# A change to a kernel

A Trainium2 kernel in Tile. Each change is traced through the code before it is run; then its result is given, and at the end why.

## The inputs

From the reference program:

~~~python
D_MODEL = 2048
BATCH = 1
SEQ = 512
DEPTH = 1
CHUNK = 64
Q_BLOCK = 128
EPS = 1e-6
ROPE_THETA = 10000.0
M_HEADS = 4
M_DV = D_MODEL // 2 // M_HEADS
M_DQK = M_DV // 2
M_CONV = 4
GATE_CAP = 15.0
M_WIDTH = M_HEADS * M_DV
A_HEADS = 8
A_DH = D_MODEL // 2 // A_HEADS // 2
A_DV = 2 * A_DH
A_WIDTH = A_HEADS * A_DV
D_FF = -(-8 * D_MODEL // (3 * 256)) * 256
N_MQK = M_HEADS * M_DQK
IN_SIZES = (N_MQK, N_MQK, M_WIDTH, M_WIDTH, M_HEADS, M_HEADS,
            2 * A_HEADS * A_DH, 2 * A_HEADS * A_DH, A_WIDTH)
N_IN = sum(IN_SIZES)
kernel_name = "hybrid_mlstm_diffattn_block"
_drawn_inputs = setup_inputs
def setup_inputs(seed: int = 0) -> dict:
    key = jax.random.key(seed)
    ks = jax.random.split(key, 20)
    f32 = jnp.float32
    def nrm(k, shape, s):
        return s * jax.random.normal(k, shape, f32)
    return {
        "x": nrm(ks[0], (BATCH, SEQ, D_MODEL), 1.0),
        "norm1_g": 1.0 + nrm(ks[1], (DEPTH, D_MODEL), 0.02),
        "w_in": nrm(ks[2], (DEPTH, D_MODEL, N_IN), D_MODEL ** -0.5),
        "conv_w": nrm(ks[3], (DEPTH, M_CONV, 2 * N_MQK), M_CONV ** -0.5),
        "conv_b": nrm(ks[4], (DEPTH, 2 * N_MQK), 0.02),
        "b_igate": nrm(ks[5], (DEPTH, M_HEADS), 0.1),
        "b_fgate": jnp.linspace(3.0, 6.0, M_HEADS, dtype=f32)[None, :] + nrm(ks[6], (DEPTH, M_HEADS), 0.1),
        "mnorm_g": 1.0 + nrm(ks[7], (DEPTH, M_HEADS, M_DV), 0.02),
        "lambda_q1": nrm(ks[8], (DEPTH, A_DH), 0.1),
        "lambda_k1": nrm(ks[9], (DEPTH, A_DH), 0.1),
        "lambda_q2": nrm(ks[10], (DEPTH, A_DH), 0.1),
        "lambda_k2": nrm(ks[11], (DEPTH, A_DH), 0.1),
        "subln_g": 1.0 + nrm(ks[12], (DEPTH, A_DV), 0.02),
        "w_out": nrm(ks[13], (DEPTH, M_WIDTH + A_WIDTH, D_MODEL), (M_WIDTH + A_WIDTH) ** -0.5),
        "norm2_g": 1.0 + nrm(ks[14], (DEPTH, D_MODEL), 0.02),
        "w_gate": nrm(ks[15], (DEPTH, D_MODEL, D_FF), D_MODEL ** -0.5),
        "w_up": nrm(ks[16], (DEPTH, D_MODEL, D_FF), D_MODEL ** -0.5),
        "w_down": nrm(ks[17], (DEPTH, D_FF, D_MODEL), D_FF ** -0.5),
        "final_g": 1.0 + nrm(ks[18], (D_MODEL,), 0.02),
    }
def setup_inputs(seed=0):
    import zlib
    import numpy as np
    out = dict(_drawn_inputs(seed))
    spreads = {}
    factors = {'conv_b': 8.0,
     'b_igate': 64.0,
     'mnorm_g': 89.601,
     'lambda_k1': 8.0,
     'lambda_q2': 8.0,
     'subln_g': 65.441,
     'norm2_g': 12.471,
     'final_g': 22.878}
    for name, (base, spread) in spreads.items():
        noise = np.random.default_rng([zlib.crc32(name.encode()), seed]).standard_normal(out[name].shape)
        drawn = base * np.exp(spread * noise) if base else spread * noise
        out[name] = __import__('jax').numpy.asarray(drawn.astype(out[name].dtype))
    for name, factor in factors.items():
        out[name] = (out[name] * factor).astype(out[name].dtype)
    return out
~~~

## The kernel

This version passes the check below. Parts that the changes do not touch are left out, as marked.

~~~python
import math
from contextlib import ExitStack
from functools import partial
from itertools import chain
import concourse.bass as bass
import concourse.tile as tile
from concourse import mybir
F32 = mybir.dt.float32
F32R = mybir.dt.float32r
AF = mybir.ActivationFunctionType
ALU = mybir.AluOpType
AX = mybir.AxisListType
S = 512
D = 2048
KT = D // 128
NFB = 5632 // 256
NWARM = 9
NSP = 4
CHUNKS = [4, 2]
EPS = 1e-6
CAP = 15.0
LAM_INIT = 0.8 - 0.6 * math.exp(0.0)
PACK = [("g2", 16), ("mg", 8), ("sg", 1), ("cw", 32), ("cb", 8), ("bg", 8),
        ("lam", 256), ("ident", 128), ("tri", 128), ("ones", 128)]
PACK_N = sum(n for _, n in PACK)
def build(nc, tc, ctx, a, out):
    def pool(name, bufs, **kw):
        return ctx.enter_context(tc.tile_pool(name=name, bufs=bufs, **kw))
    cp = pool("const", 1)
    pc = pool("small", 2)
    pa = pool("pa", 32)
    pW = pool("pw", 3)
    PS = bass.MemoryType.PSUM
    def banks_of(*pools):
        st = ExitStack()
        return st, [st.enter_context(tc.tile_pool(name=n, bufs=b, space=PS, reuse_waits="tile")) for n, b in pools]
    psum = list(banks_of(("acc", 4), ("aux", 4)))
    dram = pool("dr", 1, space=bass.MemoryType.DRAM)
    def stage(*pools):
        st = ExitStack()
        return st, [st.enter_context(tc.tile_pool(name=n, bufs=b, reuse_waits="tile")) for n, b in pools]
    early, (pT, pS) = stage(("pt", 10), ("ps", 35))
    uid = [0]
    def nm(p):
        uid[0] += 1
        return f"{p}_{uid[0]}"
    def tA():
        return pa.tile([128, 512], F32R, tag="A", name=nm("A"))
    def tS(dt=F32):
        return pS.tile([128, 516], dt, tag="S", name=nm("S"))
    def tT(dt=F32):
        return pT.tile([128, 512], dt, tag="T", name=nm("T"))
    def tacc():
        return psum[1][0].tile([128, 512], F32, tag="acc", name=nm("acc"))
    def taux():
        return psum[1][1].tile([128, 512], F32, tag="aux", name=nm("aux"))
    def tc_(n, p=128, name="c"):
        return cp.tile([p, n], F32, tag=nm("t" + name), name=nm(name))
    def tsm(n, p=128, tag="sm"):
        return pc.tile([p, n], F32, tag=tag, name=nm(tag), bufs=1 if n > 64 else 6 if n == 1 else 2)
    junk = tc_(512, name="junk")
    V, SC, G, PE = nc.vector, nc.scalar, nc.gpsimd, nc.tensor
# ... lines 63 to 74 left out
    def split(hi, lo, src, scale=None):
        if scale is None:
            SC.copy(hi, src)
            V.tensor_tensor(lo, src, hi.bitcast(F32), ALU.subtract)
        else:
            SC.activation(hi, src, AF.Copy, scale=scale)
            V.scalar_tensor_tensor(lo, src, scale, hi.bitcast(F32), ALU.mult, ALU.subtract)
    seq, issued, used, limit = [], [], [0], [0]
    LA = 2
    def issue():
        src, n = seq[len(issued)]
        raw = pW.tile([128, 1024], F32, tag="raw", name=nm("raw"), bufs=7)
        hi = pW.tile([128, 1024], F32R, tag="whi", name=nm("whi"))
        lo = pW.tile([128, 1024], F32R, tag="wlo", name=nm("wlo"))
        parts = 1 if issued else 2
        m = n // parts
        for p in range(parts):
            cs = slice(p * m, p * m + m)
            nc.sync.dma_start(raw[:, cs], src[:, cs])
            split(hi[:, cs], lo[:, cs], raw[:, cs])
            if not issued and p == 0:
                load_x((1,))
        issued.append((hi, lo))
    def granule():
        i = used[0]
        used[0] += 1
        while len(issued) <= min(i + LA, limit[0] - 1):
            issue()
        g = issued[i]
        issued[i] = None
        return g
    queue = []
    def fill(gen, steps, slots):
        queue.append([gen, steps / slots, 0.0])
    now = [0]
    def slot():
        now[0] += 1
        if queue:
            f = queue[0]
            f[2] += f[1]
            while f[2] >= 1.0 - 1e-9:
                f[2] -= 1.0
                if next(f[0], StopIteration) is StopIteration:
                    queue.pop(0)
                    break
    def drain():
        while queue:
            for _ in queue[0][0]:
                pass
            queue.pop(0)
    def three(acc, lh, ll, rh, rl, first, last):
        PE.matmul(acc, lh, rh, start=first, stop=False)
        PE.matmul(acc, lh, rl, start=False, stop=False)
        PE.matmul(acc, ll, rh, start=False, stop=last)
    def proj_tok(ng, n, xh, xl, evac, at=None):
        accs = [tacc() for _ in range(4)]
        for g in range(ng):
            if at is not None:
                at(g)
            wh, wl = granule()
            for tt in range(4):
# ... lines 136 to 143 left out
                slot()
    def proj_feat(xh, xl, banks, done):
        for g in range(4):
            wh, wl = granule()
            for f in range(2):
                for j in range(4):
                    k = 4 * g + j
                    cs = slice(j * 256 + f * 128, j * 256 + f * 128 + 128)
                    first, last = k == 0, k == 15
                    PE.matmul(banks[f], wh[:, cs], xh[k], start=first, stop=False)
                    PE.matmul(banks[f], wh[:, cs], xl[k], start=False, stop=False)
                    PE.matmul(banks[f], wl[:, cs], xh[k], start=False, stop=last)
                    if j % 2 == 1:
                        if last:
# ... lines 158 to 172 left out
    def row_broadcast(dst, col):
        ps = taux()
        for tt in range(4):
            b = tsm(128, tag="rb")
            V.tensor_scalar(b, ones, col[:, tt:tt + 1], None, ALU.mult)
            PE.matmul(ps[:, tt * 128:tt * 128 + 128], b, ident, start=True, stop=True)
        SC.copy(dst, ps)
    xh, xl, xrs = [None] * KT, [None] * KT, [None] * KT
    ssum = tS()[:, :512]
    def load_x(kts):
        for kt in kts:
            xr = tS()[:, :512]
            nc.sync.dma_start(xr, a["xT"][kt])
            xh[kt], xl[kt] = tA(), tA()
            split(xh[kt], xl[kt], xr, scale=g1[:, kt:kt + 1])
            xrs[kt] = xr
    def squares(kts):
        for kt in kts:
            if kt == 0:
                SC.activation(ssum, xrs[kt], AF.Square)
            else:
                sq = tT()
                SC.activation(sq, xrs[kt], AF.Square)
                V.tensor_tensor(ssum, ssum, sq, ALU.add)
    neglam = tc_(1, name="neglam")
    sg8 = tc_(1, name="sg8")
    def scalars():
        lm = tsm(128, tag="lm")
        V.tensor_tensor(lm[:, 0:64], c["lam"][:, 0:64], c["lam"][:, 64:128], ALU.mult)
        V.tensor_tensor(lm[:, 64:128], c["lam"][:, 128:192], c["lam"][:, 192:256], ALU.mult)
        ls = tsm(2, tag="ls")
        V.tensor_reduce(ls, lm.rearrange("p (a d) -> p a d", a=2), AX.X, ALU.add)
        le = tsm(2, tag="le")
        SC.activation(le, ls, AF.Exp)
        V.tensor_tensor(neglam, le[:, 1:2], le[:, 0:1], ALU.subtract)
        V.tensor_scalar(neglam, neglam, -LAM_INIT, None, ALU.add)
        V.tensor_scalar(sg8, c["sg"], 1.0 - LAM_INIT, None, ALU.mult)
# ... lines 210 to 213 left out
    def stats1():
        ps = taux()
        for tt in range(4):
            PE.matmul(ps[:, tt:tt + 1], ssum[:, tt * 128:tt * 128 + 128], ones[:, 0:1], start=True, stop=True)
        var = tsm(4, tag="var")
        V.tensor_scalar(var, ps[:, 0:4], 1.0 / D, EPS, ALU.mult, ALU.add)
        rsqrt(rstd, var, 4)
        V.tensor_scalar(hrstd, rstd, 0.5, None, ALU.mult)
        row_broadcast(bc1, rstd)
        for i in range(2):
            nc.sync.dma_start(rot[i], a["rot"][i])
            V.tensor_tensor(rot[i], rot[i], bc1, ALU.mult)
    def rope(acc):
        xs, r = tT(), tT()
        for b in range(4):
            o = b ^ 1
            SC.copy(xs[b * 32:b * 32 + 32, :], acc[o * 32:o * 32 + 32, :])
        V.tensor_tensor(r, acc, rot[0], ALU.mult)
        V.tensor_tensor(xs, xs, rot[1], ALU.mult)
        V.tensor_tensor(r, r, xs, ALU.add)
        return r
    C = (slice(0, 64), slice(64, 128))
    def queries(acc):
        r = rope(acc)
        res = []
        for i in range(2):
            t = tS(F32R)[:, :512]
            SC.copy(t[C[i], :], r[C[i], :])
            V.tensor_tensor(t[C[1 - i], :], r[C[i], :], t[C[i], :].bitcast(F32), ALU.subtract)
            res.append(t)
        return res
    def keys(acc):
        r = rope(acc)
        his, los = [], []
        for i in range(2):
            t, l = tS(F32R)[:, :512], tS(F32R)[:, :512]
            SC.copy(t[C[i], :], r[C[i], :])
            G.tensor_copy(t[C[1 - i], :], t[C[i], :])
            V.tensor_tensor(l[C[i], :], r[C[i], :], t[C[i], :].bitcast(F32), ALU.subtract)
            G.tensor_copy(l[C[1 - i], :], l[C[i], :])
            his.append(t)
            los.append(l)
        return his + los
    def av_proj(at=None):
        res = []
        def evac(tt, acc):
            t = tS()
            SC.activation(t[:, :512], acc, AF.Copy, scale=rstd[:, tt:tt + 1])
            res.append(t)
        proj_tok(8, 512, xh, xl, evac, at)
        return res
# ... lines 265 to 267 left out
    def attention():
# ... lines 269 to 298 left out
        def turn(i):
            qt = i % 4
            w = qt * 128 + 128
            e = E.pop(i)[0]
            pt = taux()
            for k in range(qt + 1):
                PE.transpose(pt[:, k * 128:k * 128 + 128], e[:, k * 128:k * 128 + 128], ident)
            aT[i] = tT()
            SC.copy(aT[i][:, :w], pt[:, :w])
        def values(i):
            h, qt = divmod(i, 4)
            w = qt * 128 + 128
            if qt == 0:
                po[h] = taux()
            t = aT.pop(i)
            hs = slice(h % 4 * 128, h % 4 * 128 + 128)
            for k in range(qt + 1):
# ... lines 316 to 318 left out
            if qt == 3:
                ot = tS()
                SC.copy(ot[:, :512], po.pop(h))
                ots.append(ot)
        def factors(g):
            cs = slice(g * 16, g * 16 + 16)
            var = tsm(16, tag="var16")
            V.tensor_tensor(var, ss[:, cs], r0[:, cs], ALU.mult)
            V.tensor_tensor(var, var, r0[:, cs], ALU.mult)
            V.tensor_scalar(var, var, 1.0 / 128, EPS, ALU.mult, ALU.add)
            sc = tsm(16, tag="sc16")
            rsqrt(sc, var, 16)
            V.tensor_tensor(r0[:, cs], sc, r0[:, cs], ALU.mult)
        def normed(h):
            on = tT()
            V.tensor_tensor(on.rearrange("p (a d) -> p a d", a=4), ots[h][:, :512].rearrange("p (a d) -> p a d", a=4),
                            r0[:, h * 4:h * 4 + 4].unsqueeze(2).broadcast_to([128, 4, 128]), ALU.mult)
            ots[h] = None
            return on
        def out(on):
            ps = taux()
            for qt in range(4):
                qs = slice(qt * 128, qt * 128 + 128)
                PE.transpose(ps[:, qs], on[:, qs], ident)
            hf = tS()
            SC.activation(hf[:, :512], ps, AF.Copy, scale=sg8)
            haf.append(hf)
        on = {}
        for i in range(41):
# ... lines 348 to 350 left out
            for g in range(2):
                h = i - g * 16 - 21
                if 0 <= h < 4:
                    out(on.pop(g * 4 + h))
                if 0 <= h + 1 < 4:
                    on[g * 4 + h + 1] = normed(g * 4 + h + 1)
# ... lines 357 to 394 left out
    ps = taux()
# ... lines 396 to 399 left out
    for h in range(8):
        banks = [tacc(), tacc()]
        qk = []
        proj_feat(xh, xl, banks, lambda f: qk.append((queries, keys)[f](banks[f])))
        heads.append((now[0], qk))
    mvh = [[None, None] for _ in range(4)]
    mvl = [[None, None] for _ in range(4)]
    gsb = tc_(32, name="gsb")
    def mv_tiles(tt, pr):
        if mvh[tt][pr] is None:
            for m, x in ((mvh, 1.0), (mvl, 0.0)):
                m[tt][pr] = tS(F32R)[:, :516].rearrange("p (a d) -> p a d", a=2)
                SC.activation(m[tt][pr][:, :, 256:258], ones[:, 0:4].rearrange("p (a d) -> p a d", a=2), AF.Copy, scale=x)
        return mvh[tt][pr], mvl[tt][pr]
# ... lines 414 to 430 left out
    def gates():
# ... lines 432 to 438 left out
        cr = tsm(16, tag="gc")
        V.scalar_tensor_tensor(cr, u1, -1.0, e, ALU.add, ALU.subtract)
        ru = tsm(16, tag="gr")
        V.reciprocal(ru, u1)
        V.tensor_tensor(cr, cr, ru, ALU.mult)
        lf = tsm(16, tag="glf")
        SC.activation(lf, u1, AF.Ln)
        V.tensor_tensor(lf, cr, lf, ALU.subtract)
        yield
        ps = taux()
        PE.matmul(ps[:, 0:16], tri, lf, start=True, stop=True)
        PE.matmul(ps[:, 16:32], ones, lf, start=True, stop=True)
        F = tc_(32, name="F")
# ... lines 452 to 454 left out
        V.scalar_tensor_tensor(u.rearrange("p (t g) -> p t g", g=4), thv[:, :, 0:4], CAP,
                               F[:, 0:16].rearrange("p (t g) -> p t g", g=4), ALU.mult, ALU.subtract)
        yield
        ps = taux()
# ... lines 459 to 461 left out
        M = tsm(128, p=16, tag="Mr")
# ... lines 463 to 466 left out
        ps = taux()
# ... lines 468 to 480 left out
        md = dram.tile([16, 128], F32, name="md")
# ... lines 482 to 484 left out
        ps = taux()
# ... lines 486 to 523 left out
    def mlstm(h, q, k):
# ... lines 525 to 527 left out
        mbv = mb.rearrange("p (i t) -> p i t", i=4)
        nc.sync.dma_start(mbv, src)
        mmv = mm.rearrange("p (i t) -> p i t", i=4)
        G.affine_select(mmv, mbv, pattern=[[0, 4], [1, 128]], compare_op=ALU.is_ge, fill=1e30, base=0,
                        channel_multiplier=-1)
        for _ in range(6):
            yield
        n = [tS(), tS()]
        for p in range(2):
            P = {}
            for j2 in range(p + 1):
                s = taux()
                for J in (2 * j2, 2 * j2 + 1):
                    ks = slice(J * 128, J * 128 + 128)
                    qr = slice(p * 256, p * 256 + 256)
                    three(s[:, J % 2 * 256:J % 2 * 256 + 256], k[0][:, ks], k[1][:, ks], q[0][:, qr], q[1][:, qr],
                          True, True)
                d, hi, lo = tT(), tT(F32R), tT(F32R)
                for J in (2 * j2, 2 * j2 + 1):
                    for I in (2 * p, 2 * p + 1):
                        if I >= J:
                            b = (J * 4 + I) * 4 + h
                            o = J % 2 * 256 + I % 2 * 128
                            SC.activation(d[:, o:o + 128], (mmv if I == J else mbv)[:, I, :], AF.Exp,
                                          scale=-1.0, bias=gt["bias"][:, b:b + 1])
                            P[J, I] = hi[:, o:o + 128], lo[:, o:o + 128]
                for cs in (slice(0, 512),) if j2 < p else (slice(0, 256), slice(384, 512)):
                    V.scalar_tensor_tensor(d[:, cs], s[:, cs], qs, d[:, cs], ALU.mult, ALU.mult)
                    split(hi[:, cs], lo[:, cs], d[:, cs])
                yield
            yield
            for I in (2 * p, 2 * p + 1):
                ps = taux()
                for J in range(I + 1):
                    three(ps[:, 0:258], *P[J, I], mvh[J][h // 2][:, h % 2, :], mvl[J][h // 2][:, h % 2, :],
                          J == 0, J == I)
                i = I * 4 + h
                dn = tsm(1, tag="dn")
                V.tensor_copy(dn, ps[:, 256:257])
                V.scalar_tensor_tensor(dn, dn, -1.0, dn, ALU.mult, ALU.max)
                V.tensor_tensor(rr[:, i:i + 1], dn, gt["clamp"][:, i:i + 1], ALU.max)
                SC.activation(junk[:, :256], ps[:, 0:256], AF.Square, accum_out=mss[:, i:i + 1])
                SC.copy(n[I // 2][:, (I % 2) * 256:(I % 2) * 256 + 256], ps[:, 0:256])
                yield
        num.append(n)
    for h in range(4):
        banks = [tacc(), tacc()]
        qk = []
        proj_feat(xh, xl, banks, lambda f: qk.append(conv(banks[f], 2 * h + f)))
        drain()
        fill(mlstm(h, *qk), 15, 15.5 if h < 3 else 24)
    msc = tc_(16, name="msc")
    def mnorm():
        V.reciprocal(rr, rr)
        var = tsm(16, tag="var16")
        V.tensor_tensor(var, mss, rr, ALU.mult)
        V.tensor_tensor(var, var, rr, ALU.mult)
        V.tensor_scalar(var, var, 1.0 / 256, EPS, ALU.mult, ALU.add)
        rsqrt(msc, var, 16)
        V.tensor_tensor(msc, msc, rr, ALU.mult)
        V.tensor_scalar(msc, msc, 0.5, None, ALU.mult)
    hmT = []
    def mo_proj(ch):
        hm = []
        def evac(tt, acc):
            t = tS()
            SC.activation(t[:, :512], acc, AF.Tanh, scale=hrstd[:, tt:tt + 1])
            for hh in range(2):
                h = 2 * ch + hh
                cs = slice(hh * 256, hh * 256 + 256)
                V.tensor_scalar(t[:, cs], t[:, cs], 1.0, msc[:, tt * 4 + h:tt * 4 + h + 1], ALU.add, ALU.mult)
                V.tensor_tensor(t[:, cs], t[:, cs], num[h][tt // 2][:, (tt % 2) * 256:(tt % 2) * 256 + 256], ALU.mult)
            hm.append(t)
        def at(g):
            if ch == 0 and g == 6:
                drain()
                mnorm()
        proj_tok(8, 512, xh, xl, evac, at)
        return hm
    def hm_split(ch, hm):
        for j in range(4):
            ps = taux()
            for tt in range(4):
                PE.transpose(ps[:, tt * 128:tt * 128 + 128], hm[tt][:, j * 128:j * 128 + 128], ident)
            hi, lo = tA(), tA()
            split(hi, lo, ps, scale=c["mg"][:, ch * 4 + j:ch * 4 + j + 1])
            hmT.append((hi, lo))
            yield
    hm0 = mo_proj(0)
    def ha_split():
        for hf in haf:
            hi, lo = tA(), tA()
            split(hi, lo, hf[:, :512])
            haT.append((hi, lo))
            yield
    fill(chain(hm_split(0, hm0), ha_split()), 12, 28)
    hm1 = mo_proj(1)
    drain()
    fill(hm_split(1, hm1), 4, 14)
    x1d = dram.tile([4, 4, 128, 512], F32, name="x1d")
    ss2 = tc_(16, name="ss2")
    late = []
    h2 = [{} for _ in range(4)]
    class Rows:
        def __init__(self, i):
            self.i = i
        def __getitem__(self, k):
            return (haT + hmT)[k][self.i]
    def tX(dt=F32):
        return late[1].tile([128, 512], dt, tag="x", name=nm("x"), bufs=12)
    def tH(n):
        if n < 2:
            return late[2].tile([128, 512], F32R, tag="h", name=nm("h"), bufs=28)
        return tA()
    def h2_sums(n, xs, ms):
        v = xs.rearrange("p (m j t c) -> p m j t c", m=2, j=2, t=2)
        X = lambda j, t: v[:, ms, j - 1, t - 1, :]
        def put(name, src):
            if name not in h2[n]:
                h2[n][name] = tH(n), tH(n)
            hi, lo = (t.rearrange("p (m c) -> p m c", m=2)[:, ms] for t in h2[n][name])
            split(hi, lo, src)
        def tmp():
            return tX().rearrange("p (m c) -> p m c", m=2)[:, ms]
        put("X11", X(1, 1))
        T1, T2 = tmp(), tmp()
        V.tensor_tensor(T1, X(1, 2), X(1, 1), ALU.subtract)
        V.tensor_tensor(T2, X(2, 2), T1, ALU.subtract)
        put("T2", T2)
        yield
        V.tensor_tensor(X(1, 2), X(2, 2), X(1, 2), ALU.subtract)
        put("T3", X(1, 2))
        put("T1", T1)
        put("X21", X(2, 1))
        yield
        V.tensor_tensor(X(2, 1), X(2, 1), T2, ALU.subtract)
        put("T4", X(2, 1))
        put("X22", X(2, 2))
        yield
    def h2_turn(n, xs, x1, j):
        ps = taux()
        for tt in range(4):
            PE.transpose(ps[:, tt * 128:tt * 128 + 128], x1[tt][:, j * 128:j * 128 + 128], ident)
        SC.activation(xs[:, j * 512:j * 512 + 512], ps, AF.Copy, scale=c["g2"][:, n * 4 + j:n * 4 + j + 1])
    def tXS():
        return late[3].tile([128, 2048], F32, tag="xs", name=nm("xs"), bufs=1)
    def h2_split(n, x1):
        xs = tXS()
        for j in range(4):
            h2_turn(n, xs, x1, j)
            yield
        yield from h2_sums(n, xs, slice(0, 2))
    def open_late():
        drain()
        early.close()
        st, pools = stage(("lx", 1), ("lh", 1), ("ls", 1))
        late.extend([st] + pools)
    for n in range(4):
        x1 = []
        def load_x1():
            for tt in range(4):
                t = tX()
                x1.append(t)
                V.tensor_copy(t[:, 0:1], msc[:, 0:1])
                nc.sync.dma_start(t, a["x"][tt * 128:tt * 128 + 128, n * 512:n * 512 + 512])
        def at(g):
            if g == 4:
                if n == 0:
                    open_late()
                load_x1()
        def evac(tt, acc):
            t = x1[tt]
            V.tensor_tensor(t, acc, t, ALU.add)
            SC.activation(junk, t, AF.Square, accum_out=ss2[:, tt * 4 + n:tt * 4 + n + 1])
            G.dma_start(x1d[tt, n], t)
        proj_tok(8, 512, Rows(0), Rows(1), evac, at)
        drain()
        if n < 3:
            fill(h2_split(n, x1), 7, 16)
    def col_stats(dst, ss):
        var = tsm(4, tag="var")
        V.tensor_reduce(var, ss.rearrange("p (a b) -> p a b", a=4), AX.X, ALU.add)
        V.tensor_scalar(var, var, 1.0 / D, EPS, ALU.mult, ALU.add)
        rsqrt(dst, var, 4)
    rstd2 = tc_(4, name="rstd2")
    bc2 = bc1
    actd = dram.tile([2, NFB, 2, 128, 512], F32, name="actd")
    actv = dram.tile([2, 7, 2 * NSP, 128, 512], F32, name="actv")
    LAP = 2
    ORDER = ["P1", "P6", "P7", "P5", "P2", "P4", "P3"]
    RIGHT = {"P1": "X11", "P6": "T2", "P7": "T3", "P5": "T1", "P2": "X21", "P4": "T4", "P3": "X22"}
    def tW(tag, dt=F32, bufs=3):
        return pW.tile([128, 1024], dt, tag=tag, name=nm(tag), bufs=bufs)
    DOWN = ["P1", "P5", "P3", "P7", "P2", "P6", "P4"]
    more = []
    def tR():
        return more[1].tile([128, 1024], F32, tag="raw2", name=nm("raw2"), bufs=7)
    def left_factors():
        def loads(w, g):
            r = []
            for q in range(4):
                t = tW("raw", bufs=7)
                nc.sync.dma_start(t, a[w][g, q])
                r.append(t)
            return r
        def parts(src):
            hi, lo = tW("whi", F32R), tW("wlo", F32R)
            split(hi, lo, src)
            return hi, lo
        todo = [(w, g) for g in range(NFB) for w in ("w_g", "w_u")]
        nxt = loads(*todo[0])
        for i in range(len(todo)):
            w11, w12, w21, w22 = nxt
            yield parts(w11)
            s1 = tW("raw", bufs=7)
            V.tensor_tensor(s1, w21, w22, ALU.add)
            V.tensor_tensor(w21, w11, w21, ALU.subtract)
            V.tensor_tensor(w11, s1, w11, ALU.subtract)
            yield parts(w11)
            yield parts(w21)
            yield parts(s1)
            if i + 1 < len(todo):
                nxt = loads(*todo[i + 1])
            yield parts(w12)
            yield parts(w22)
            V.tensor_tensor(w12, w12, w11, ALU.subtract)
            yield parts(w12)
        def load(u, i, h):
            j, n = ((0, 0), (0, 1), (1, 1), (1, 0))[i]
            t = tR() if (h if u else i > 1) else tW("raw", bufs=7)
            nc.sync.dma_start(t, a["w_ds"][u // 2, u % 2, j, n, h])
            return t
        order = [(u, i, h) for u in range(2 * NSP) for i in range(4) for h in range(2)]
        got = {}
        pos = [0]
        def upto(k):
            while pos[0] < min(k, len(order)):
                got[order[pos[0]]] = load(*order[pos[0]])
                pos[0] += 1
        upto(4)
        for u in range(2 * NSP):
            for pi, name in enumerate(DOWN):
                if u or pi:
                    upto(8 * u + (8, 8, 8, 10, 10, 12, 14)[pi])
                for h in range(2):
                    B11, B12, B22, B21 = (got.get((u, i, h)) for i in range(4))
                    t, o = {"P1": (B11, None), "P5": (B11, B12), "P3": (B22, None), "P7": (B12, B22),
                            "P2": (B21, None), "P6": (B11, B22), "P4": (B21, B11)}[name]
                    if o is not None:
                        V.tensor_tensor(t, t, o, ALU.add)
                    yield parts(t)
    gen = left_factors()
    ahead = []
    def factor(lap=LAP):
        while len(ahead) <= lap:
            ahead.append(next(gen, None))
        return ahead.pop(0)
    def product(bank, w, name, ms=range(8)):
        for m in ms:
            cs = slice(m * 128, m * 128 + 128)
            xs = slice(m % 2 * 256, m % 2 * 256 + 256)
            hi, lo = (t[:, xs] for t in h2[m // 2][name])
            PE.matmul(bank, w[0][:, cs], hi, start=m == 0, stop=False)
            PE.matmul(bank, w[0][:, cs], lo, start=False, stop=False)
            PE.matmul(bank, w[1][:, cs], hi, start=False, stop=m == 7)
    def stats2():
        col_stats(rstd2, ss2)
        yield
        row_broadcast(bc2, rstd2)
        yield
    st2 = stats2()
    L, R = slice(0, 256), slice(256, 512)
    cur_v = {}
    more_a, nAA = [], [0]
    def tAA():
        nAA[0] += 1
        if (nAA[0] - 1) % 38 < 32:
            return tA()
        return more_a[0].tile([128, 512], F32R, tag="aa", name=nm("aa"))
    def variant(ci, name, into):
        v = ["P1", "P7", "P2", "P4", "P5", "P6", "P3"].index(name)
        into[name] = []
        for h in range(2):
            into[name].append((tAA(), tAA()))
            for p in range(2):
                nc.sync.dma_start(into[name][h][p].bitcast(F32), actv[p, v, 2 * ci + h])
    later = []
    def group(scale, done, first=False, last=False):
        banks = {}
        ps, u, C1, C2 = (tX() for _ in range(4))
        def bank(name):
            if name not in banks:
                banks[name] = (tacc, taux)[len(banks) % 2]()[:, L]
            return banks[name]
        def add(out_, name, other):
            V.tensor_tensor(out_, banks[name], other, ALU.add)
        def after(name):
            if later and name in ("P1", "P6", "P7", "P2"):
                later.pop(0)()
            if name == "P1":
                SC.copy(ps[:, L], banks[name])
            if name == "P6":
                add(u[:, L], name, ps[:, L])
            if name == "P7":
                add(u[:, R], name, u[:, L])
            if name == "P5":
                add(C2[:, R], name, u[:, R])
                add(ps[:, R], name, u[:, L])
            if name == "P2":
                add(C1[:, L], name, ps[:, L])
            if name == "P4":
                add(C2[:, L], name, u[:, R])
                done(1, C2)
            if name == "P3":
                add(C1[:, R], name, ps[:, R])
                done(0, C1)
        order = list(ORDER)
        if first:
            xs = tXS()
            ws = {}
            for i, name in enumerate(order[:3]):
                ws[name] = factor(0)
                product(bank(name), ws[name], name_of(name), range(6))
                if i < 2:
                    for j in (2 * i, 2 * i + 1):
                        h2_turn(3, xs, x1, j)
                    for _ in h2_sums(3, xs, slice(i, i + 1)):
                        pass
            for name in order[:3]:
                product(bank(name), ws[name], name_of(name), range(6, 8))
                after(name)
            order = order[3:]
            next(st2)
        for name in order:
            w = factor()
            product(bank(name), w, name_of(name))
            if first and name == "P2":
                next(st2)
            after(name)
            if last:
                i = {"P1": 0, "P6": 1, "P5": 2, "P4": 3}.get(name)
                if i is not None:
                    variant(0, DOWN[i], cur_v)
    def name_of(p):
        return RIGHT[p]
    for g in range(NFB):
        sl = [None, None]
        def gate(i, t):
            V.tensor_tensor(t, t, bc2, ALU.mult)
            SC.activation(t, t, AF.Silu)
            sl[i] = t
        def up(i, t):
            V.tensor_tensor(t, t, sl[i], ALU.mult)
            def halves(t):
                hi, lo = tX(F32R)[:, :t.shape[1]], t.bitcast(F32R)
                split(hi, lo, t)
                return hi, lo
            if g >= 4 * NSP:
                def keep(t, g=g, i=i):
                    for p, r in enumerate(halves(t)):
                        G.dma_start(actd[p, g, i], r.bitcast(F32))
                later.append(partial(keep, t))
                return
            sl[i] = t
            if i == 1:
                return
            C1, C2 = sl
            Sa, Sb = tX(), tX()
            V.tensor_tensor(Sa[:, L], C1[:, R], C2[:, R], ALU.subtract)
            V.tensor_tensor(Sa[:, R], Sa[:, L], C1[:, L], ALU.subtract)
            V.tensor_tensor(Sb[:, L], C2[:, L], Sa[:, R], ALU.add)
            V.tensor_tensor(C1[:, R], C1[:, L], C1[:, R], ALU.subtract)
            cs = slice(g % 2 * 256, g % 2 * 256 + 256)
            def keep(k, t, g=g, cs=cs):
                for p, r in enumerate(halves(t)):
                    r = r.bitcast(F32)
                    if k == 6:
                        G.dma_start(actv[p, 6, g // 2, :, cs], r)
                    else:
                        G.dma_start(actv[p, k:k + 2, g // 2, :, cs].rearrange("v p c -> p v c"),
                                    r.rearrange("p (v c) -> p v c", v=2))
            later.extend(partial(keep, k, t) for k, t in ((0, C1), (2, C2), (4, Sa), (6, Sb[:, L])))
        group(None, gate, first=g == 0)
        group(None, up, last=g == NFB - 1)
    for f in later:
        f()
    late[0].close()
    mst, (pM, pAA) = stage(("mm", 1), ("aa", 6))
    more_a.append(pAA)
    more.extend(stage(("rr", 1)))
    more[1:] = more[1]
    class Gated:
        def __init__(self, b0, nb):
            self.b0, self.nb, self.got = b0, nb, []
        def more(self, new):
            if len(self.got) < 2 * self.nb:
                b = self.b0 + len(self.got) // 2
                for i in range(2):
                    self.got.append((new(), new()))
                    for p in range(2):
                        nc.sync.dma_start(self.got[-1][p].bitcast(F32), actd[p, b, i])
    M = [{}, {}]
    psum[0].close()
    pst, (pP1,) = banks_of(("p1", 2))
    psum[:] = banks_of(("pair", 2))
    chunks = [Gated(4 * NSP, CHUNKS[0]), Gated(4 * NSP + CHUNKS[0], CHUNKS[1])]
    NEXT = {(0, 3): 0, (0, 5): 1, (1, 1): 2, (1, 2): 3, (1, 3): 4, (1, 4): 5, (1, 5): 6}
    def product_down(banks, w, name, h, fresh_, done_):
        for m in range(2):
            rs = slice(m * 512, m * 512 + 512)
            hi, lo = got_v[name][h]
            for tt in range(2):
                ts = slice(m * 256 + tt * 128, m * 256 + tt * 128 + 128)
                three(banks[tt], hi[:, ts], lo[:, ts], w[0][:, rs], w[1][:, rs],
                      fresh_ and h == 0 and m == 0, done_ and h == 1 and m == 1)
    for u in range(2 * NSP):
        ci, dg = divmod(u, 2)
        if dg == 0:
            cur_v = [cur_v if ci == 0 else cur_v[1], {}]
        got_v = cur_v[0]
        for pi, name in enumerate(DOWN):
            if u == 0 and pi < 3:
                variant(0, DOWN[4 + pi], got_v)
            nxt = NEXT.get((dg, pi))
            if nxt is not None:
                if ci + 1 < NSP:
                    variant(ci + 1, DOWN[nxt], cur_v[1])
                elif nxt < CHUNKS[0]:
                    chunks[0].more(tAA)
            if name == "P1":
                if ci == 0:
                    M[dg][name] = pP1.tile([128, 1024], F32, tag="p1", name=nm("p1"))
                bank, fresh_, done_ = M[dg][name], ci == 0, ci == NSP - 1
            else:
                bank, fresh_, done_ = psum[1][0].tile([128, 1024], F32, tag="pair", name=nm("pair")), True, True
            banks = bank[:, 0:512], bank[:, 512:1024]
            for h in range(2):
                product_down(banks, factor(), name, h, fresh_, done_)
            if name == "P1":
                continue
            if ci == 0:
                M[dg][name] = pM.tile([128, 1024], F32, tag="M", name=nm("M"), bufs=12)
                SC.copy(M[dg][name], bank)
            else:
                V.tensor_tensor(M[dg][name], bank, M[dg][name], ALU.add)
    psum[0].close()
    psum[:] = banks_of(("acc", 4))
    more[0].close()
    limit[0] = len(seq)
    last, (pB,) = stage(("fb", 1),)
    x1 = [[None] * 4 for _ in range(4)]
    def combine(dg):
        P1, P2, P3, P4, P5, P6, P7 = (M[dg][f"P{i}"] for i in range(1, 8))
        def out_(t, i, n):
            for tl in range(2):
                tt = 2 * i + tl
                x1[tt][2 * dg + n] = t[:, tl * 512:tl * 512 + 512]
                SC.activation(x1[tt][2 * dg + n], x1[tt][2 * dg + n], AF.Copy, scale=rstd2[:, tt:tt + 1])
                G.dma_start(x1[tt][2 * dg + n], x1d[tt, 2 * dg + n], accum_op=ALU.add)
        V.tensor_tensor(P2, P2, P1, ALU.add)
        out_(P2, 0, 0)
        V.tensor_tensor(P6, P6, P1, ALU.add)
        yield
        V.tensor_tensor(P7, P7, P6, ALU.add)
        V.tensor_tensor(P4, P4, P7, ALU.add)
        out_(P4, 1, 0)
        yield
        V.tensor_tensor(P3, P3, P5, ALU.add)
        V.tensor_tensor(P3, P3, P6, ALU.subtract)
        out_(P3, 0, 1)
        yield
        V.tensor_tensor(P5, P5, P7, ALU.subtract)
        out_(P5, 1, 1)
        yield
    def tB():
        return pB.tile([128, 512], F32R, tag="b", name=nm("b"), bufs=14)
    ssf = tc_(16, name="ssf")
    class Part:
        def __init__(self, g, i):
            self.g, self.i = g, i
        def __getitem__(self, k):
            return self.g.got[k][self.i]
    spare = iter([tAA] * 22 + [tB] * 14 + [tAA] * 4)
    def tL():
        return next(spare)()
    wL = [[], []], [[], []], [[], []], [[], []]
    def last_weights():
        for b in range(CHUNKS[-1]):
            for n in range(4):
                r = tW("raw", bufs=7)
                nc.sync.dma_start(r, a["w_d"][NFB - CHUNKS[-1] + b, n])
                yield
                for j in range(2):
                    hi, lo = tL(), tL()
                    split(hi, lo, r[:, j * 512:j * 512 + 512])
                    wL[n][0].append(hi)
                    wL[n][1].append(lo)
                yield
    q, nb = chunks[0], CHUNKS[0]
    wait = last_weights()
    steps = chain(combine(0), combine(1))
    for n in range(4):
        def evac(tt, acc):
            t = x1[tt][n]
            V.scalar_tensor_tensor(t, acc, rstd2[:, tt:tt + 1], t, ALU.mult, ALU.add)
        def at(g):
            if g < 2:
                next(steps)
            if n > 0 and (n, g) != (3, 3):
                next(wait, None)
                if n > 1:
                    next(wait, None)
            if n == 3 and g >= nb - 2:
                chunks[1].more(tL)
        proj_tok(nb, 512, Part(q, 0), Part(q, 1), evac, at)
# ... lines 1043 to 1050 left out
    for i in range(2):
        t = tW("raw", bufs=7)
        nc.sync.dma_start(t, a["final_g"][:, i * 1024:i * 1024 + 1024].broadcast_to([128, 1024]))
        fg += [t[:, 0:512], t[:, 512:1024]]
# ... lines 1055 to 1083 left out
def _layout(np, inp):
# ... lines 1085 to 1087 left out
    def cols(v):
        return np.asarray(v).reshape(-1, 128).T
    def tok(w, n):
        k = w.shape[0]
        return w.reshape(k // 256, 2, 128, w.shape[1] // n, n).transpose(3, 0, 2, 1, 4).reshape(
            w.shape[1] // n, k // 256, 128, 2 * n)
    def blocks(w):
        return w.reshape(8, 2, 128, w.shape[1] // 256, 2, 128).transpose(3, 4, 1, 2, 0, 5).reshape(
            w.shape[1] // 256, 4, 128, 1024)
    def feat(w):
        return w.reshape(4, 4, 128, w.shape[1] // 256, 256).transpose(3, 0, 2, 1, 4).reshape(
            w.shape[1] // 256, 4, 128, 1024)
# ... lines 1100 to 1113 left out
    def row(v):
        return np.broadcast_to(np.asarray(v).reshape(1, -1), (128, np.asarray(v).size))
# ... lines 1116 to 1119 left out
    i = np.arange(128)
    parts = {
        "g2": cols(inp["norm2_g"][0]), "mg": cols(inp["mnorm_g"][0]),
        "sg": cols(inp["subln_g"][0]), "cw": cw, "cb": cb,
# ... lines 1124 to 1127 left out
    }
    pack = np.concatenate([parts[n] for n, _ in PACK], axis=1)
    arrays = {
        "x": x, "xT": x.T.reshape(KT, 128, S), "pack": pack, "rot": rot, "g1": cols(inp["norm1_g"][0]), "final_g": inp["final_g"].reshape(1, D),
# ... lines 1132 to 1135 left out
def program(arrays):
    from contextlib import ExitStack
    import concourse.bacc as bacc
    nc = bacc.Bacc("TRN2", target_bir_lowering=False, num_devices=1, dynamic_dma_scratch_size=2048)
    a = {k: nc.dram_tensor(f"in_{k}_dram", v.shape, mybir.dt.from_np(v.dtype), kind="ExternalInput").ap()
         for k, v in arrays.items()}
    out = nc.dram_tensor("out_0_dram", (S, D), F32, kind="ExternalOutput").ap()
    with tile.TileContext(nc) as tc, ExitStack() as ctx:
        build(nc, tc, ctx, a, out)
    return nc, {f"in_{k}_dram": v for k, v in arrays.items()}
def kernel(**inputs):
    import numpy as np
    from concourse.bass_utils import run_bass_kernel_spmd
    nc, feed = program(_layout(np, {k: np.asarray(v) for k, v in inputs.items()}))
    r = run_bass_kernel_spmd(nc, [feed], core_ids=[0])
    return r.results[0]["out_0_dram"].reshape(1, S, D)
~~~

## The check

Each version is built for the chip and then run in the instruction-level simulator with its race detector on. The run must end, and the outputs must be finite and agree with the reference within bounds. A version can fail by a data race, a semaphore race, a deadlock, NaN or inf, wrong values, a read of memory that it has not written, or a refusal by the build. The simulator fills memory that was never written with NaN and refuses most reads of bytes that still belong to an earlier tile. Tile gives a tile its slot at its first write; tiles of one tag take their slots in the order in which the code first writes them, while other ready work may be reordered; a deadlock over slots is found when the kernel is built.

## Change 1, to the kernel above

~~~diff
--- before.py
+++ after.py
@@ -725,9 +725,11 @@
     def left_factors():
         def loads(w, g):
             r = []
-            for q in range(4):
+            for q, q2 in ((0, None), (2, 3), (0, 2), (1, None), (3, None)):
                 t = tW("raw", bufs=7)
                 nc.sync.dma_start(t, a[w][g, q])
+                if q2 is not None:
+                    G.dma_start(t, a[w][g, q2], accum_op=ALU.add)
                 r.append(t)
             return r
         def parts(src):
@@ -737,20 +739,17 @@
         todo = [(w, g) for g in range(NFB) for w in ("w_g", "w_u")]
         nxt = loads(*todo[0])
         for i in range(len(todo)):
-            w11, w12, w21, w22 = nxt
+            w11, s1, s3, w12, w22 = nxt
             yield parts(w11)
-            s1 = tW("raw", bufs=7)
-            V.tensor_tensor(s1, w21, w22, ALU.add)
-            V.tensor_tensor(w21, w11, w21, ALU.subtract)
-            V.tensor_tensor(w11, s1, w11, ALU.subtract)
+            V.tensor_tensor(w11, w11, s1, ALU.add)
             yield parts(w11)
-            yield parts(w21)
+            yield parts(s3)
             yield parts(s1)
             if i + 1 < len(todo):
                 nxt = loads(*todo[i + 1])
             yield parts(w12)
             yield parts(w22)
-            V.tensor_tensor(w12, w12, w11, ALU.subtract)
+            V.tensor_tensor(w12, w12, w11, ALU.add)
             yield parts(w12)
         def load(u, i, h):
             j, n = ((0, 0), (0, 1), (1, 1), (1, 0))[i]
@@ -821,22 +820,22 @@
             return banks[name]
         def add(out_, name, other):
             V.tensor_tensor(out_, banks[name], other, ALU.add)
+        def less(out_, name, other):
+            V.tensor_tensor(out_, banks[name], other, ALU.subtract)
         def after(name):
-            if later and name in ("P1", "P6", "P7", "P2"):
-                later.pop(0)()
             if name == "P1":
                 SC.copy(ps[:, L], banks[name])
             if name == "P6":
-                add(u[:, L], name, ps[:, L])
+                V.tensor_tensor(u[:, L], ps[:, L], banks[name], ALU.subtract)
             if name == "P7":
                 add(u[:, R], name, u[:, L])
             if name == "P5":
-                add(C2[:, R], name, u[:, R])
-                add(ps[:, R], name, u[:, L])
+                less(C2[:, R], name, u[:, R])
+                V.tensor_tensor(ps[:, R], u[:, L], banks[name], ALU.subtract)
             if name == "P2":
                 add(C1[:, L], name, ps[:, L])
             if name == "P4":
-                add(C2[:, L], name, u[:, R])
+                less(C2[:, L], name, u[:, R])
                 done(1, C2)
             if name == "P3":
                 add(C1[:, R], name, ps[:, R])
~~~

### Trace

1. The hunks, in order.
 - `loads`: five `raw` tiles (tag bufs=7) per weight group in place of four. Two of them receive a second DMA on the GpSimd queue with `accum_op=ALU.add`.
 - `left_factors` body: the unpacking becomes `w11, s1, s3, w12, w22`. The separate `s1` allocation and its sum go, and S2 and S4 are formed by additions.
 - `group`: `less` is added. The lines `if later and name in ("P1", "P6", "P7", "P2"):` and `later.pop(0)()` leave `after`. The signs for P6, P5 and P4 change. PSUM `acc`/`aux` banks and the `x` tiles `ps`, `u`, `C1`, `C2` are touched.

2. What does each tile of `loads` hold? Pairs (0,None), (2,3), (0,2), (1,None), (3,None) give A11, s1 = A21+A22, s3 = A11+A21, A12, A22. The unpacking order matches. The old names were A11, A12, A21, A22 for q=0..3, so q=2 is A21 and q=3 is A22. `_layout` is partly left out, but no hunk touches it, so the stored blocks are unchanged.

3. Is the accumulate ordered after the load? `nc.sync.dma_start(t, ...)` writes t, and `G.dma_start(t, ..., accum_op=ALU.add)` then reads and writes t. The Trainium skill on DMA says that two DMAs over the same bytes need a wait on the first one's completion semaphore, and that accumulation is possible only from GpSimd. The issue is on `G`, both sides are F32 as in `x1d` accumulation in `combine`, and both DMAs go through one tracked tile, so a write-after-write dependence is recorded and the wait generated. The destination names each element once. This place is closed.

4. Does the algebra hold with s3 = A11 + A21 where the old code had A11 − A21? The printed right factors are T1 = X12−X11, T2 = X22−T1, T3 = X22−X12, T4 = X21−T2. The new left factors are S2 = A11+A21+A22 and S4 = A12+S2.
 - Now uL = P1−P6, uR = P7+P1−P6.
 - C2L = P4−uR = A22(X21−T2) − (A11+A21)T3 − A11X11 + (A11+A21+A22)T2. With T2−T3 = X11 this is A22X21 + A21X11, which is right.
 - C2R = P5−uR = (A21+A22)(X12−X11) + A21X11 + A22T2 = A21X12 + A22X22, right.
 - C1R = P3+uL−P5 = A12X22 + S2(X22−T2) + A11X11 − S1T1. With X22−T2 = T1 this leaves A12X22 + A11T1 + A11X11 = A12X22 + A11X12, right.
 - C1L = P2+P1 is unchanged.
 The changed values therefore close.

5. Operands: `V.tensor_tensor(u[:, L], ps[:, L], banks[name], ALU.subtract)` takes one PSUM and one SBUF input, as does the P5 line. The Trainium skill on PSUM allows one PSUM tensor input to a VectorE instruction. `ps[:, L]` is written at P1 by `SC.copy`, `u[:, L]` at P6, `u[:, R]` at P7, all before P5. Every read has a writer.

6. The `raw` slots: at `nxt = loads(...)` the earlier item still has w11 (S2), w12 and w22 unread in part, while s3 and s1 are already split. Three live plus five new make eight against seven. Does the fifth load wait for ever? It is w22 of the next item. It waits for the release of w11, w12 or w22 of this item. `parts(w12)` and `parts(w22)` need only `whi`/`wlo` slots, freed by products of earlier factors, none of which needs the fifth load. The load can be delayed by them but not caught in a cycle. First trip: only five are live. Last trip: `i + 1 < len(todo)` is false. Here the cost is time only.

7. Next is the removed pop. Who else calls the functions in `later`? Entries are put in by `later.append(partial(keep, t))` for g >= 16 and `later.extend(partial(keep, k, t) ...)` for g < 16. The only other call is `for f in later:` / `f()`, after the whole `for g in range(NFB)` loop. Nothing is lost from the list: 16·4 + 6·2 = 76 calls, all made at the end. So the DRAM tensors would still receive data in program order, provided that the tiles survive.

8. How many `x` slots does the list hold meanwhile? `tX` is `tag="x", bufs=12`. Each `keep` reads its tile `t` in `halves`, by `split(hi, lo, t)` and the DMA. A tile's slot is released only after all its accessors, and these accessors now stand after group 22.
 - g=0: gate takes ps, u, C1, C2; up takes ps, u, C1, C2; then `Sa, Sb = tX(), tX()`. The gate's four and the up's ps and u are released. Held: up's C1, C2 and Sa, Sb. That is 4.
 - g=1: likewise, so 8 are held. The peak during its up group is 4 held + 2 gate + 4 = 10, which fits.
 - g=2, gate: 8 held + ps, u, C2, C1 = 12. This still fits. Afterwards ps and u free, leaving 8 + 2 gate results = 10.
 - g=2, up: ps is written at P1 (11) and u at P6 (12). At P5, `less(C2[:, R], name, u[:, R])` is the first write to C2 and needs a thirteenth slot.

9. Can any of the twelve be released before that write? The two gate tiles are last read in `up`, at `V.tensor_tensor(t, t, sl[i], ALU.mult)`, with t being this very C2 or C1. `u` is last read at P4, in `less(C2[:, L], name, u[:, R])`, which writes C2. `ps` has its last read at P3, after `ps[:, R]` is written at P5. The eight held tiles wait for `keep`.

10. Could the scheduler bring the `keep` reads forward? `halves` begins with `hi, lo = tX(F32R)...`, so `split` first writes a new `x` tile. Tiles of one tag take slots in code order, and those hi tiles come after every `x` tile of groups 2 to 21. The hi cannot get a slot before C2 of g=2 does, and the held C1 of g=0 is not released before its split into that hi. The cycle is closed: C2 waits for a release, the release waits for `keep`, `keep` waits for its turn behind C2.

11. Did the removed line prevent this? With it, four pops per group call (P1, P6, P7, P2) came in the next gate group, so the four entries of a g < 16 were emptied there, before its up group. No remaining line does that.

12. Would a stale read come first instead? A slot is not handed on while a recorded accessor is outstanding, so the build stops at the cycle rather than overwriting C1 of g=0.

13. Weighing: the algebra, the accumulating loads and the `raw` slots close. The `x` tag needs a thirteenth slot in the up group of g=2 on every schedule, and none can be released. The forecast is a slot deadlock, found when the kernel is built.

Verdict before the run: it deadlocks (chance of passing: 3 in 100).

### Result

The version deadlocked.

~~~text
DeadlockException: Deadlock detected!
Tile A_2767_17484 (needed by I-17486, InstDMACopy from kernel.py::812) is waiting for a slot of tag 'A' of pool 'pa' (bufs=32); all of that tag's slots are held by A_1359_7014, A_1360_7015, A_1363_7022, A_1364_7023, A_1368_7045, A_1369_7046, A_1370_7049, A_1371_7050, A_1372_7053, A_1373_7054, A_1374_7070, A_1375_7071, A_1376_7074, A_1377_7075, A_1405_7265, A_1406_7266, A_1409_7273, A_1410_7274, A_1411_7278, A_1412_7279, A_1413_7282, A_1414_7283, A_1415_7286, A_1416_7287, A_1417_7291, A_1418_7292, A_1419_7295, A_1420_7296, A_2760_17446, A_2761_17447, A_2762_17450, A_2763_17451.
Tile x_1588_8515 (needed by I-8647, InstTensorTensor from kernel.py::824) is waiting for a slot of tag 'x' of pool 'lx' (bufs=12); all of that tag's slots are held by x_1463_7574, x_1464_7575, x_1491_7803, x_1492_7804, x_1525_8044, x_1526_8045, x_1553_8273, x_1554_8274, x_1557_8281, x_1558_8282, x_1585_8512, x_1586_8513.
Tile acc_1640_8891 (needed by I-8892, InstMatmult from kernel.py::789) is waiting for a slot of tag 'acc' of pool 'acc' (bufs=4); all of that tag's slots are held by acc_1608_8654, acc_1614_8716, acc_1623_8757, acc_1634_8829.
Tile aux_1643_8921 (needed by I-8922, InstMatmult from kernel.py::789) is waiting for a slot of tag 'aux' of pool 'aux' (bufs=4); all of that tag's slots are held by aux_1605_8622, aux_1611_8684, aux_1626_8787, aux_1637_8859.
Tile whi_1641_8917 (needed by I-8919, InstTensorCopy from kernel.py::77) is waiting for a slot of tag 'whi' of pool 'pw' (bufs=3); all of that tag's slots are held by whi_1632_8825, whi_1635_8855, whi_1638_8887.
Tile raw_1659_9051 (needed by I-9052, InstDMACopy from kernel.py::730) is waiting for a slot of tag 'raw' of pool 'pw' (bufs=7); all of that tag's slots are held by raw_1627_8813, raw_1628_8815, raw_1629_8818, raw_1630_8821, raw_1631_8823, raw_1657_9046, raw_1658_9048.
If the tiles on a line above must be live at the same time, raise bufs= for their tag or give some of them another tag.
[cut]
~~~

## Trying a fix

Steps 8 to 10 found it. `x_1588_8515`, first written by `less` at line 824, is C2 of g=2's up group. Its twelve blockers fit the count: eight kept tiles (x_1463 to x_1554), gate results x_1557 and x_1558, then ps and u, x_1585 and x_1586.

~~~diff
--- before.py
+++ after.py
@@ -824,4 +824,6 @@
             V.tensor_tensor(out_, banks[name], other, ALU.subtract)
         def after(name):
+            if later and name in ("P1", "P6", "P7", "P2"):
+                later.pop(0)()
             if name == "P1":
                 SC.copy(ps[:, L], banks[name])
~~~

The four entries of a pair are now called in the next gate group, so its four kept `x` tiles are released before that group's up tiles pile up, as in the passing version. The changed signs keep each product's tile writes at the same places. The remaining risk is in the five `raw` loads: three live tiles plus five exceed seven slots, but the fifth can wait for w22 or w12 without a cycle. The accumulating DMAs also remain untested by the first run's build failure. Chance of passing: 87 in 100.

The patched version passed the check.

The run confirms that restoring the pop lets the build finish and the outputs agree; the patched version was not run on a chip. It cures the fault and gives up only the removal of the pop. The accumulating loads, the five-tile `loads` and the new signs stay, but passed only together, so none is proven alone. Emptying `later` at the end of each trip of `for g in range(NFB):` is another place to mend; it was not tried.

## Why change 1 failed

The deciding rule is that tiles of one tag get their slots in the order of their first writes, and that a slot is freed only after its tile's last use. The check's description gives the order, and `bufs=12` gives the number of slots. Before the change, `later.pop(0)()` put the readers of the kept tiles, and the `x` tiles that those readers write first, into the next gate group, ahead of the following up group's tiles.

The removal also made a second fault. A DMA that reads DRAM tiles must stand after the DMAs that write them: Tile orders accesses as the code gives them, so it cannot make a load wait for a write that comes later. `variant(0, DOWN[i], cur_v)` runs in the last group, and the writes to `actv` would come only in `for f in later:`. The build stopped before this could show, and the restored pops mend it too.

On a chip. The build stops while the instructions are being ordered, so no program exists and nothing reaches a chip.

The trace in hindsight. One conclusion is false: step 7 says that the DRAM tensors would still receive data in program order, provided that the tiles survive. The loads by `variant` in the last group come before the deferred writes to `actv`, so with enough slots this version would have read DRAM not yet written. No run showed this; it follows from the printed lines.

The deadlock was decided by steps 8 to 10, which hold, and the forecast of a slot deadlock was right. The 76 deferred calls of step 7 recount correctly, as do the four pops against four entries of step 11.

Step 2 leaned on `_layout`, partly left out. Step 3 assumed that the wait between load and accumulate is generated, and step 6 that eight `raw` tiles against seven slots only delay. Its remark that only five are live on the first trip fits the loads before the loop; the `nxt = loads(...)` inside the first trip meets three live tiles like the later ones. The patched version keeps the accumulating loads, the new algebra and the five-tile `loads`, and its pass bears these out together under the check.

To carry over. When a change removes the place where deferred work is flushed inside a loop, count the slots that the deferred closures keep alive per trip against the tag's `bufs`, and check whether the closures themselves first write tiles of that same tag. Then look for any reader of their output that now comes before the flush.
